# A change to a kernel

A Trainium2 kernel in raw Bass for eight cores. Each change is traced through the code before it is run; then its result is given, and at the end why.

## The inputs

From the reference program:

~~~python
D_MODEL = 1024
BATCH = 1
SEQ = 2048
DEPTH = 1
MIX_WIDTH = D_MODEL
CONV_WIDTH = MIX_WIDTH // 2
SSM_WIDTH = MIX_WIDTH - CONV_WIDTH
CONV_KERNEL = 31
SSM_GROUP = 16
SSM_GROUPS = SSM_WIDTH // SSM_GROUP
SSM_STATE = 64
IN_COLS = 2 * CONV_WIDTH + SSM_WIDTH
FFN_HIDDEN = ((8 * D_MODEL + 3 * 256 - 1) // (3 * 256)) * 256
DT_MIN = 1e-3
DT_MAX = 1e-1
NORM_EPS = 1e-6
kernel_name = "hybrid_conformer_s5_parallel_encoder"
_drawn_inputs = setup_inputs
def setup_inputs(seed: int = 0) -> dict:
    key = jax.random.key(seed)
    ks = jax.random.split(key, 24)
    f32 = jnp.float32
    L2 = (DEPTH, 2)
    def nrm(k, shape, scale):
        return jax.random.normal(k, shape, f32) * scale
    def gain(k, shape):
        return 1.0 + 0.05 * jax.random.normal(k, shape, f32)
    n_idx = jnp.arange(SSM_STATE, dtype=f32)
    a_im_base = jnp.broadcast_to(math.pi * n_idx, L2 + (SSM_GROUPS, SSM_STATE))
    return {
        "x": jax.random.normal(ks[0], (BATCH, SEQ, D_MODEL), f32),
        "mix_norm_pre": gain(ks[1], (DEPTH, D_MODEL)),
        "mix_norm_post": gain(ks[2], (DEPTH, D_MODEL)),
        "w_in": nrm(ks[3], (DEPTH, D_MODEL, IN_COLS), D_MODEL ** -0.5),
        "conv_dw_w": nrm(ks[4], (DEPTH, CONV_KERNEL, CONV_WIDTH), CONV_KERNEL ** -0.5),
        "conv_dw_b": nrm(ks[5], (DEPTH, CONV_WIDTH), 0.02),
        "conv_ln_g": gain(ks[6], (DEPTH, CONV_WIDTH)),
        "conv_ln_b": nrm(ks[7], (DEPTH, CONV_WIDTH), 0.02),
        "ssm_a_re": -0.5 + 0.01 * jax.random.normal(ks[8], L2 + (SSM_GROUPS, SSM_STATE), f32),
        "ssm_a_im": a_im_base + 0.01 * jax.random.normal(ks[9], L2 + (SSM_GROUPS, SSM_STATE), f32),
        "ssm_log_dt": jax.random.uniform(ks[10], L2 + (SSM_GROUPS,), f32, math.log(DT_MIN), math.log(DT_MAX)),
        "ssm_b_re": nrm(ks[11], L2 + (SSM_GROUPS, SSM_STATE, SSM_GROUP), (2 * SSM_GROUP) ** -0.5),
        "ssm_b_im": nrm(ks[12], L2 + (SSM_GROUPS, SSM_STATE, SSM_GROUP), (2 * SSM_GROUP) ** -0.5),
        "ssm_c_re": nrm(ks[13], L2 + (SSM_GROUPS, SSM_GROUP, SSM_STATE), (2 * SSM_STATE) ** -0.5),
        "ssm_c_im": nrm(ks[14], L2 + (SSM_GROUPS, SSM_GROUP, SSM_STATE), (2 * SSM_STATE) ** -0.5),
        "ssm_d": nrm(ks[15], (DEPTH, SSM_WIDTH), 1.0),
        "ssm_glu_w": nrm(ks[16], (DEPTH, SSM_WIDTH, SSM_WIDTH), SSM_WIDTH ** -0.5),
        "ssm_glu_b": nrm(ks[17], (DEPTH, SSM_WIDTH), 0.02),
        "w_out": nrm(ks[18], (DEPTH, MIX_WIDTH, D_MODEL), MIX_WIDTH ** -0.5),
        "ffn_norm_pre": gain(ks[19], (DEPTH, D_MODEL)),
        "ffn_norm_post": gain(ks[20], (DEPTH, D_MODEL)),
        "ffn_w_gate": nrm(ks[21], (DEPTH, D_MODEL, FFN_HIDDEN), D_MODEL ** -0.5),
        "ffn_w_up": nrm(ks[22], (DEPTH, D_MODEL, FFN_HIDDEN), D_MODEL ** -0.5),
        "ffn_w_down": nrm(ks[23], (DEPTH, FFN_HIDDEN, D_MODEL), FFN_HIDDEN ** -0.5),
    }
def setup_inputs(seed=0):
    import zlib
    import numpy as np
    out = dict(_drawn_inputs(seed))
    spreads = {}
    factors = {'conv_ln_b': 4.017,
     'ssm_a_re': 200.0,
     'ssm_glu_b': 8.0,
     'ssm_a_im': 34.608,
     'ssm_log_dt': 37.296,
     'ssm_b_re': 48.248,
     'ssm_b_im': 48.28,
     'ssm_c_re': 47.488,
     'ssm_c_im': 48.432}
    for name, (base, spread) in spreads.items():
        noise = np.random.default_rng([zlib.crc32(name.encode()), seed]).standard_normal(out[name].shape)
        drawn = base * np.exp(spread * noise) if base else spread * noise
        out[name] = __import__('jax').numpy.asarray(drawn.astype(out[name].dtype))
    for name, factor in factors.items():
        out[name] = (out[name] * factor).astype(out[name].dtype)
    return out
~~~

## The kernel

This version passes the check below. Parts that the changes do not touch are left out, as marked.

~~~python
import math
from contextlib import ExitStack
import concourse.bass as bass
from concourse import mybir
F32 = mybir.dt.float32
F32R = mybir.dt.float32r
I32 = mybir.dt.int32
ALU = mybir.AluOpType
ACT = mybir.ActivationFunctionType
P = 128
CORES = 8
EPS = 1e-6
MAGIC = 12582912.0
GROUPS, GROUP = 32, 16
CONV_TAPS = 31
CH = 8
GQ = 8
GR = 4
SUP = 32
RUN = 8
LEVELS = 5
# ... lines 22 to 38 stand in the diff
        t[n] for n in ("x_own", "x_columns", "x_rows", "x_units", "w_units"))
    out = t["out"]
    TOK, D = x_own.shape
    KD = D // P
    NT = TOK // P
    TAPS, CT = CONV_TAPS, D // 2 // P
    CW = CT * P
    G, H = GROUPS, GROUP
    NP_ = P // 2
    T = x_rows.shape[0]
    NC = T // CH
    OC = TOK // CH
    RC = NC - OC
    NSUP = RC // SUP
# ... lines 53 to 58 stand in the diff
    STEPS = NBLK * KD
    BC = UB // CH
    PAIR = 2 * BC
    ROUNDS = NBLK // 2 * G // GR
    UNITS = ROUNDS // 2
    assert CH * H == P and 2 * NP_ == P and OC == SUP and NSUP == CORES - 1 and KD == 8 and NT == 2
    W_U, W_VG, W_GLU, W_OUT_C, W_OUT_S = 0, 4, 12, 14, 18
# ... lines 66 to 71 left out
        return nc.dram_tensor(name, shape, F32, kind="Internal").ap()
    u_d = scratch("u_scratch", [NBLK, G, H, CH, BC])
    t_d = scratch("t_scratch", [QUARTERS, H, 2 * CH, GQ * H])
    with ExitStack() as ctx:
        def sb(name, shape, dt=F32, scope=ctx):
            return scope.enter_context(nc.sbuf_tensor(name, shape, dt))
        def sem(name):
            return ctx.enter_context(nc.semaphore(name))
        def sems(name, n):
            return [sem(f"{name}{i}") for i in range(n)]
        def over(*layouts):
            made, sizes = [], []
            for layout in layouts:
                size = 0
                with ExitStack() as scope:
                    for name, shape, *dt in layout:
                        made.append(scope.enter_context(nc.sbuf_tensor(name, shape, *(dt or [F32]))))
                        size += -(-math.prod(shape[1:]) // 8) * 8
                sizes.append(size)
            sb("under_" + layouts[0][0][0], [P, max(sizes)])
            return made
        ident = sb("ident", [P, P])
# ... lines 94 to 100 stand in the diff
        for n, w in SMALL:
            small[n] = cst[:, at:at + w]
            at += w
        lam_re, lam_im, ldt, g_mix, g_ffn, ln_g, ln_b, glu_b, conv_b, mask = (small[n] for n in (
# ... lines 105 to 110 stand in the diff
        part = sb("part", [P, 8])
        rstd = sb("rstd", [P, 16])
        ssq_b = sb("ssq_b", [P, NBLK, 4])
        std_b = sb("std_b", [P, NBLK, 4])
        rstd_b = sb("rstd_b", [P, NBLK, 4])
        epsc = sb("epsc", [P, 1])
        halfpi = sb("halfpi", [P, 1])
        fscope = ExitStack()
        hid_hi = sb("hid_hi", [P, FT, TOK], F32R, fscope)
        hid_lo = sb("hid_lo", [P, FT, TOK], F32R, fscope)
        act_t = sb("act_t", [P, 2, TOK], F32, fscope)
        x1_diag = sb("x1_diag", [P, NT, P], F32, fscope)
        tmp = sb("tmp", [P, NT, D], F32, fscope)
        fscope.close()
# ... lines 125 to 133 stand in the diff
        pf = sb("pf", [P, 2, G, CH])
        qr_t = sb("qr_t", [P, LEVELS + 1, G])
        qi_t = sb("qi_t", [P, LEVELS + 1, 2, G])
        ar_t = sb("ar_t", [P, G, RUN])
        ai_t = sb("ai_t", [P, 2, G, RUN])
        br_t = cst[:, 0:3 * G].rearrange("p (g n) -> p g n", n=OC // RUN - 1)
        pt = sb("pt", [P, GQ, H, CH])
        sup = sb("sup", [P, 2, G, NSUP])
        b_in, own_rstd, m_in, sg = over(
# ... lines 143 to 145 left out
        pv, pvi, pw, g12, t1, t2, chunk_pw, _, ci_t, cr_t, xb, z_ch = over(
# ... lines 147 to 149 left out
            [("xb", [P, NT, D]), ("z_ch", [P, CT, TOK])])
        g1, g2 = g12[:, 0:G * H], g12[:, G * H:2 * G * H]
        gg_even, bb, pe, s_sb, z_tok = over(
            [("gg_even", [P, 2, GQ, H, CH]), ("bb", [P, 2, G, H]), ("pe", [P, 2, G, CH])],
            [("s_sb", [P, 2, 2, GQ, PAIR])],
            [("z_tok", [P, G // GR, P])])
        gg = lambda q: (gg_even, gg_odd)[q % 2]
# ... lines 157 to 167 stand in the diff
        bank2 = lambda b: ps[:, b:b + 2, :].rearrange("p a n -> p (a n)")
        raw_landed = sems("raw_landed", RAW)
# ... lines 170 to 175 stand in the diff
        names = """table_loaded small_in w_first x_first consts_in ident_zero ident_ready pool_consts row_squares hid_up squares std_ready diag_made
# ... lines 177 to 183 stand in the diff
            xb_landed gp_in mixed_ready mix_std x1_std tmp_made rows_added x1_ready part_ready
            tp2_ready hi2_done lo2_done silu_h hid_made hid_hi_done down_ready ffn_std out_stored"""
        s = {n: sem(n) for n in names.split()}
        u_landed = sems("u_landed", 2)
# ... lines 188 to 201 left out
        def direct_done(i):
            slot = place["w", i] % RAW
# ... lines 204 to 209 left out
        def weights_of_u_used(kk):
            step = STEPS - KD + 2 * kk + 1
            return x_used[step % XR], step // XR + 1
# ... lines 213 to 217 left out
        def _(sp):
            def store_u(b):
                for m in range(CT):
                    sp.wait_ge(s["u_evac"], CT * b + m + 1)
                    sp.dma_start(u_d[b, m * GQ:(m + 1) * GQ].rearrange("g h j c -> (g h) (j c)"), u_st[:, m, :])\
                        .then_inc(s["u_stored"], 16)
            def load_u(unit):
                pair, q = divmod(unit, QUARTERS)
                sp.wait_ge(s["u_stored"], 16 * CT * 2 * (pair + 1))
                if unit >= 2:
                    sp.wait_ge(s["st_ready"], 4 * (unit - 1))
                for half in range(2):
                    sp.dma_start(u_sb[:, unit % 2, :, half * BC:(half + 1) * BC],
                                 u_d[2 * pair + half, q * GQ:(q + 1) * GQ].rearrange("g h j c -> (h j) g c"))\
                        .then_inc(u_landed[unit % 2], 16)
            def load_own_u():
                sp.dma_start(u_own[:], u_d[0, :, :, :, 0:OC].rearrange("g h j c -> (h j) g c"))\
                    .then_inc(s["u_own_in"], 16)
            def store_responses():
                sp.wait_ge(s["lf_done"], QUARTERS)
# ... lines 238 to 240 left out
                sp.wait_ge(s["t_stored"], 16 * QUARTERS)
# ... lines 242 to 244 left out
            def store_lag0():
                sp.wait_ge(s["l_evac"], 1)
                sp.wait_ge(s["t_placed"], 16 * QUARTERS)
                for q in range(QUARTERS):
                    sp.dma_start(t_d[q, :, CH - 1], l0[:, q].rearrange("p g n -> p (g n)"))\
                        .then_inc(s["lag0_stored"], 16)
            def load_toeplitz(q):
                sp.wait_ge(s["lag0_stored"], 16 * QUARTERS)
                if q:
                    sp.wait_ge(s["m_laid"], q)
                else:
                    sp.wait_ge(s["own_normed"], KD)
# ... lines 257 to 262 stand in the diff
                    sp.dma_start(xb[:, n, :], x_own[n * P:(n + 1) * P, :]).then_inc(s["xb_landed"], 16)
                sp.wait_ge(s["xy_laid"], 2 * QUARTERS)
                for gain, n in ((gp_mix, "mix_norm_post"), (gp_ffn, "ffn_norm_post")):
                    sp.dma_start(gain[:], t[n][0].partition_broadcast(P)).then_inc(s["gp_in"], 16)
            load = lambda to, of: sp.dma_start(to, of).then_inc(s["consts_in"], 16)
            def load_w(kk):
                sp.dma_start(w_s[:, kk, :], w_units[W_U + kk]).then_inc(w_landed[kk], 16)
            def load_out_c(k):
                slot = out_slot(k)
                sp.wait_ge(*weights_of_u_used(slot))
# ... lines 273 to 279 stand in the diff
                      ("x", 3): (lambda: load(b_in[:], t["s5_b"][:]), lambda: load(cc[:, 0:2], t["s5_c"][:]),
                                 lambda: load(dd[:].rearrange("p g h -> p (g h)"), t["s5_d"][:])),
                      ("x", 10): (lambda: store_u(0),), ("x", 13): (lambda: store_u(1), lambda: load_u(0), lambda: load_u(1)),
# ... lines 283 to 293 stand in the diff
            for n, (kind, i) in enumerate(stream):
                units = x_units if kind == "x" else w_units
                if n >= RAW:
                    sp.wait_ge(*freed(n - RAW))
                if n == 0:
                    sp.dma_start(raw[:, n, UB:D], units[i][:, UB:D]).then_inc(raw_landed[n], 16)
                else:
                    sp.dma_start(raw[:, n % RAW, :], units[i]).then_inc(raw_landed[n % RAW], 16)
                for piece in beside.get((kind, i), ()):
                    piece()
            for n in range(2 * NT):
                cols = slice(n % 2 * 512, (n % 2 + 1) * 512)
                sp.wait_ge(s["rows_added"], 2 * NT + n + 1)
                sp.dma_start(out[n // 2 * P:(n // 2 + 1) * P, cols], xb[:, n // 2, cols]).then_inc(s["out_stored"], 16)
            sp.wait_ge(s["out_stored"], 32 * NT)
# ... lines 309 to 324 left out
        def fold_unit(engine, link_, unit, b1, b2, levels):
# ... lines 326 to 329 left out
            if levels[0] == LEVELS - 1:
                engine.wait_ge(s["st_evac"], st_evacs(2 * unit + 1, 1))
            for level in levels:
                half = n << level
                cur, prev = runs[:, :, :, SUP * n - half:], runs[:, :, :, SUP * n - 2 * half:SUP * n - half]
                of = lambda a: a.rearrange("p a g n -> p a (g n)")[:, :, 0:GQ * half]\
# ... lines 336 to 354 left out
        def low_part(engine, i):
            n = place["w", i]
            engine.wait_ge(whi_done[i % RING], splits(i))
# ... lines 358 to 374 left out
        def _(pool):
# ... lines 376 to 475 left out
            chunk_powers()
            pool.sem_inc(s["powers_made"], 1)
# ... lines 478 to 483 stand in the diff
            pool.wait_ge(s["lrstd_ready"], 1)
            pool.wait_ge(s["dev_done"], CT)
            for k in range(CT):
                pool.wait_ge(s["sq_done"], k + 1)
                pool.tensor_tensor(cv[:, k, :], cv[:, k, :], ln_rstd, ALU.mult).then_inc(s["norm_done"], 1)
# ... lines 489 to 493 left out
        def _(act):
            def scale_w(n):
                i, cols = n // 2, slice(n % 2 * UB, (n % 2 + 1) * UB)
# ... lines 497 to 500 left out
                act.activation(w_hi[:, i, cols], w_s[:, i, cols], ACT.Copy).then_inc(whi_done[i], 1)
            def split_hi(i):
                n = place["w", i]
                act.wait_ge(raw_landed[n % RAW], 16 * (n // RAW + 1))
                act.wait_ge(*done(i - RING))
                act.activation(w_hi[:, i % RING, :], raw[:, n % RAW, :], ACT.Copy).then_inc(whi_done[i % RING], 1)
# ... lines 507 to 527 left out
            def copy_bc(i):
                act.wait_ge(s["bc_ready"], i + 1)
                if i:
                    act.wait_ge(s["u_evac"], CT * i)
                act.activation(rstd_bc[:], ps[:, 4, :], ACT.Copy).then_inc(s["bc_copied"], 1)
            def evacuate_u(b, tiles=range(CT)):
                if b:
                    act.wait_ge(s["u_stored"], 16 * CT * b)
                for m in tiles:
# ... lines 537 to 541 left out
                    act.activation(u_st[:, m, :], ps[:, m, :], ACT.Copy).then_inc(s["u_raw"], 1)
            def evacuate_e(q):
                for r in range(4):
                    act.wait_ge(s["et_ready"], 4 * q + r + 1)
                    g0 = GQ * q + 4 * (r % 2)
                    act.activation(ef[:, r // 2, g0:g0 + 4, :], ps[:, 6 + r % 2, :].rearrange("p (g n) -> p g n", g=4),
                                   ACT.Copy).then_inc(s["e_evac"], 1)
# ... lines 549 to 559 left out
            def evacuate_states(r):
                unit = r // 2
                if r == 0:
                    act.wait_ge(s["l_ready"], QUARTERS)
                    act.wait_ge(s["et_ready"], 4 * QUARTERS)
                if unit >= 2:
                    act.wait_ge(s["folded"], unit - 1)
                gs = slice(GR * (r % 2), GR * (r % 2) + GR)
                g_own = slice(GR * r, GR * r + GR)
                first = OC if r < ROUNDS // 2 else 0
                for ri in range(2):
                    act.wait_ge(s["st_ready"], 2 * r + ri + 1)
                    v = ps[:, 6 + ri, :].rearrange("p (g c) -> p g c", g=GR)
                    to = s_sb[:, unit % 2, ri, gs, 0:PAIR - first]\
                        .rearrange("p g (w m) -> p g m w", w=SUP)
                    far = v[:, :, first:PAIR].rearrange("p g (m w) -> p g m w", w=SUP)
                    act.activation(to[0:NP_], far[0:NP_], ACT.Copy).then_inc(s["st_evac"], 1)
                    act.activation(to[NP_:P, :, ::-1, ::-1], far[NP_:P], ACT.Copy).then_inc(s["st_evac"], 1)
                    if first:
                        act.activation(sw[0:NP_, ri, g_own, 1:OC + 1], v[0:NP_, :, 0:OC], ACT.Copy)\
                            .then_inc(s["st_evac"], 1)
                        act.activation(sw[NP_:P, ri, g_own, OC:0:-1], v[NP_:P, :, 0:OC], ACT.Copy)\
                            .then_inc(s["st_evac"], 1)
# ... lines 583 to 589 left out
            def load_columns():
                act.wait_ge(s["squares"], 4 * NBLK)
# ... lines 592 to 594 left out
            def load_table(func, col):
                act.activation(std[:, col:col + 1], epsc[:, 0:1], func).then_inc(s["table_loaded"], 1)
# ... lines 597 to 624 left out
            evacuate_states(7)
            def gate_conv(m):
                i = W_VG + 2 * m + 1
                act.wait_ge(*direct_done(i))
                if m >= 2:
                    act.wait_ge(s["c_done"], m - 1)
                act.activation(sig[:, m % 2, :], ps[:, 2 * (m % 2) + 1, 0:CIN], ACT.Sigmoid)\
# ... lines 632 to 685 stand in the diff
            for half in range(2):
                act.wait_ge(s["y_ready"], half + 1)
                act.activation(z_tok[:, 4 * half:4 * half + 4, :].rearrange("p r n -> p (r n)"), ps[:, 4 + half, :],
                               ACT.Gelu_apprx_tanh).then_inc(s["z_done"], 1)
# ... lines 690 to 700 stand in the diff
                act.activation(sg[:, k, :], ps[:, 4 + k // 2, (k % 2) * TOK:(k % 2 + 1) * TOK], ACT.Sigmoid,
                               bias=glu_b[:, k:k + 1]).then_inc(s["gate_done"], 1)
            load_table(ACT.Sqrt, 14)
            for i in (W_FFN, W_FFN + 1):
                split_hi(i)
            def rms_of_product(n, col, bank, before, ready, made):
                for a in range(2):
                    act.wait_ge(*made[a])
# ... lines 709 to 712 left out
                act.activation(std[:, col:col + 1], ssq[:, 2 * col + 1:2 * col + 2], ACT.Sqrt, bias=part[:, col:col + 1],
                               scale=1.0 / D).then_inc(s[ready], 1)
# ... lines 715 to 726 left out
            for k in range(KD):
# ... lines 728 to 731 left out
                act.activation(t_hi[:, k, 0:TOK], ps[:, 4 + k % 4, k // 4 * TOK:(k // 4 + 1) * TOK], ACT.Copy,
                               scale=g_ffn[:, k:k + 1])\
                    .then_inc(s["hi2_done"], 1)
            for m in range(FT):
# ... lines 736 to 739 left out
                act.activation(act_t[:, m % 2, :], ps[:, 2 * (m % 2), 0:TOK], ACT.Silu).then_inc(s["silu_h"], 1)
# ... lines 741 to 749 left out
        def _(v):
            made = [0]
            def link(ins, wait=True):
                made[0] += 1
                ins.then_inc(s["dve_chain"], 1)
                if wait:
                    v.wait_ge(s["dve_chain"], made[0])
# ... lines 757 to 782 left out
            def low_w(n):
                i, cols = n // 2, slice(n % 2 * UB, (n % 2 + 1) * UB)
# ... lines 785 to 906 left out
                    v.tensor_tensor(u_st[:, m, :], u_st[:, m, :], rstd_bc[:], ALU.mult).then_inc(s["u_evac"], 1)
# ... lines 908 to 929 left out
            def fold_rest(unit):
                sum_unit(v, link, unit, t1[:], t2[:])
                v.sem_inc(s["folded"], 1)
            def scan_runs(steps):
                v.wait_ge(s["st_evac"], st_evacs(ROUNDS // 2 - 1, 1))
# ... lines 935 to 947 left out
            def scan_quarter(q):
# ... lines 949 to 982 left out
                for ri in range(2):
                    link(v.tensor_tensor(to[:, ri], to[:, ri], b1[:, ri], ALU.add), ri == 1)
                v.sem_inc(s["scanned"], 1)
            def gate_conv(m):
                v.wait_ge(s["sig_done"], m + 1)
                v.tensor_tensor(cin[:, m, :], ps[:, 2 * (m % 2), 0:CIN], sig[:, m % 2, :], ALU.mult)\
                    .then_inc(s["c_done"], 1)
# ... lines 990 to 995 stand in the diff
            discretise_3()
            low_w(5)
# ... lines 998 to 1065 left out
            fold(5)
            fold_rest(5)
            scan_quarter(1)
# ... lines 1069 to 1082 stand in the diff
            for k in range(CT):
                v.wait_ge(s["gate_done"], k + 1)
                v.wait_ge(s["z_placed"], 2)
                v.tensor_tensor(sg[:, k, :], sg[:, k, :], z_ch[:, k, :], ALU.mult).then_inc(s["s_done"], 1)
            def residual(n, col, bank, gain, before, ready, last=False):
                halves = [slice(a * 512, (a + 1) * 512) for a in range(2)]
# ... lines 1089 to 1100 left out
                for a, cols in enumerate(halves):
# ... lines 1102 to 1104 left out
                    v.scalar_tensor_tensor(out=xb[:, n, cols], in0=tmp[:, n, cols], scalar=rstd[:, col:col + 1],
                                           in1=xb[:, n, cols], op0=ALU.mult, op1=ALU.add).then_inc(s["rows_added"], 1)
# ... lines 1107 to 1132 left out
        def _(pe_):
# ... lines 1134 to 1141 left out
            def weight_ready(i):
                pe_.wait_ge(split_done[i % RING], splits(i))
# ... lines 1144 to 1186 left out
            def project_u(n):
# ... lines 1188 to 1192 left out
                for m in range(CT):
                    if kd == 0 and b:
                        pe_.wait_ge(s["u_raw"], CT * (b - 1) + m + 1)
                    cols = u_cols(kd, m)
# ... lines 1197 to 1201 left out
            def send_rstd(i):
                pe_.wait_ge(s["diag_made"], 4 * (i + 1))
                if i:
                    pe_.wait_ge(s["bc_copied"], i)
# ... lines 1206 to 1219 left out
            def chunk_states(r):
                unit = r // 2
                q, g0 = unit % QUARTERS, GR * (r % 2)
                pe_.wait_ge(u_landed[unit % 2], 32 * (unit // 2 + 1))
                pe_.wait_ge(s["e_evac"], 4 * QUARTERS)
                for ri in range(2):
                    if r:
                        pe_.wait_ge(s["st_evac"], st_evacs(r - 1, ri))
                    for n in range(GR):
                        last = pe_.matmul(ps[:, 6 + ri, n * PAIR:(n + 1) * PAIR], ef[:, ri, GQ * q + g0 + n, :],
                                          u_sb[:, unit % 2, g0 + n, :], start=True, stop=True)
                    last.then_inc(s["st_ready"], 1)
# ... lines 1232 to 1243 left out
            def project(i, bank, cols, ready=None):
# ... lines 1245 to 1247 left out
                for k in range(KD):
                    if ready:
                        ready(k)
                    last = split_product(ps[:, bank, 0:cols], (wh[:, k], wl[:, k]),
                                         (t_hi[:, k, 0:cols], t_lo[:, k, 0:cols]), True, k == 0, k == KD - 1)
                last.then_inc(used[i % RING], 1)
            def project_columns(i, bank, first):
                direct_ready(i)
                w = raw[:, place["w", i] % RAW, :].rearrange("p (k m) -> p k m", k=KD)
                for k in range(KD):
                    if first:
# ... lines 1259 to 1292 stand in the diff
                    halves = by_halves and n == NT - 1
                    steps = sorted(((a, j) for j in range(len(units)) for a in range(2)),
                                   key=lambda step: step if halves else step[::-1])
                    for a, j in steps:
# ... lines 1297 to 1301 left out
                        cols = slice(a * 512, (a + 1) * 512)
# ... lines 1303 to 1306 left out
                        if n == NT - 1 and a == 1:
                            last.then_inc(used[i % RING], 1)
# ... lines 1309 to 1311 left out
            def conv_rows(k):
                pe_.wait_ge(c_landed[k], 16)
                pe_.wait_ge(s["silu_done"], k + 1)
                for n in range(NT):
                    for a in range(2):
                        last = pe_.matmul(ps[:, 2 * n + a, :], cv[:, k, n * P:(n + 1) * P], w_c[:, out_slot(k), a * 512:(a + 1) * 512],
                                          start=k == 0, stop=False)
                last.then_inc(s["conv_rows_done"], 1)
# ... lines 1320 to 1332 left out
            pe_.wait_ge(s["st_evac"], st_evacs(ROUNDS - 1, 1))
            pe_.wait_ge(s["u_own_in"], 16)
            def y_round(r):
                q = r // 2
                pe_.wait_ge(s["xy_laid"], 2 * (q + 1))
                pe_.wait_ge(s["f_ready"], q + 1)
                pe_.wait_ge(s["m_laid"], q + 1)
                place_, g0 = f_at[q]
                quad = lambda n: ps[OC * n:OC * (n + 1), 4 + r // 4, r % 4 * P:(r % 4 + 1) * P]
                for n in range(GR):
                    pe_.matmul(quad(n), u_own[:, GR * r + n, :], m_sb[:, GR * r + n, :], start=True, stop=False)
                for ri in range(2):
                    for n in range(GR):
                        g = GR * r + n
                        last = pe_.matmul(quad(n), x_y[:, ri, g, :], place_[:, ri, g0 + g % GQ, :], start=False,
                                          stop=ri == 1)
                if r % 4 == 3:
                    last.then_inc(s["y_ready"], 1)
            def transpose_z():
                pe_.wait_ge(s["z_done"], 2)
                z = z_tok[:].rearrange("p r (h j) -> p j (r h)", j=CH)
                for j in range(CH):
# ... lines 1355 to 1374 stand in the diff
                i = W_GLU + m // 2
                direct_ready(i)
                w = raw[:, place["w", i] % RAW, :].rearrange("p (k m) -> p k m", k=CT)
                outs = slice((m % 2) * P, (m % 2 + 1) * P)
                for k in range(CT):
                    if m == 0 and k == 0:
                        pe_.wait_ge(s["z_placed"], 2)
# ... lines 1382 to 1389 stand in the diff
                for bank in range(4):
                    for k in (bank, bank + 4):
                        at = k // 4 * TOK + n * P
# ... lines 1393 to 1399 left out
            for m in range(FT):
                if m >= 2:
                    pe_.wait_ge(s["hid_made"], m - 1)
                for w in range(2):
                    project(W_FFN + 2 * m + w, 2 * (m % 2) + w, TOK, (lambda k: pe_.wait_ge(s["lo2_done"], k + 1)) if m == 0 and w == 0 else None)
# ... lines 1405 to 1409 left out
def kernel(**inputs):
# ... lines 1411 to 1413 left out
    x = np.ascontiguousarray(inputs["x"])[0]
# ... lines 1415 to 1417 left out
    layer = lambda n: np.asarray(inputs[n])[0]
    states = lambda a: np.moveaxis(a, 2, 1).reshape(P, *a.shape[1:2], *a.shape[3:])
# ... lines 1420 to 1426 stand in the diff
    arrays = {"s5_b": np.stack([states(layer("ssm_b_re")), states(layer("ssm_b_im"))], 1),
              "s5_c": np.stack([states(layer(n).swapaxes(2, 3)) for n in ("ssm_c_re", "ssm_c_im")], 1),
              "s5_d": np.tile(layer("ssm_d"), (GROUP, 1)),
              "mix_norm_post": np.asarray(inputs["mix_norm_post"]),
              "ffn_norm_post": np.asarray(inputs["ffn_norm_post"])}
    arrays = {n: np.ascontiguousarray(a) for n, a in arrays.items()}
# ... lines 1433 to 1476 left out
~~~

## The check

Each version is built for the chip and then run in the instruction-level simulator with its race detector on. The run must end, and the outputs must be finite and agree with the reference within bounds. A version can fail by a data race, a semaphore race, a deadlock, NaN or inf, wrong values, a read of memory that it has not written, or a refusal by the build. The simulator fills memory that was never written with NaN and refuses most reads of bytes that still belong to an earlier tile.

## Change 1, to the kernel above

~~~diff
--- before.py
+++ after.py
@@ -22,17 +22,16 @@
 HALO = 16
 UB = 512
 RAW, RING, XR = 4, 4, 4
-DR = 4
+SH, SPAN, SLOTS = 4, 284, 3
 E_AT = (12, 15, 18, 21)
 ROUND_AT = {22: 0, 23: 1, 24: 2, 25: 3, 26: 4, 28: 5, 30: 6}
 ROWS_AT = (7, 8, 9, 11, 12, 13, 14, 15, 16, 18, 19, 21, 22, 23, 24, 25)
 BC_AT = (9, 15, 23, 27)
 WARM, WARM_X1 = 10, 9
-TAP_CUTS = (0, 3, 8, 13, 18)
 HALF, HSIN, HABS, HCOS = 6, 7, 8, 18
 SMALL = [("a_re", GROUPS), ("a_im", GROUPS), ("log_dt", GROUPS), ("mix_norm_pre", 8), ("ffn_norm_pre", 8),
          ("conv_ln_g", 4), ("conv_ln_b", 4), ("ssm_glu_b", 4), ("conv_dw_b", 4), ("carry_mask", CORES - 1),
-         ("conv_dw_w", 4 * CONV_TAPS)]
+         ("conv_dw_w", P)]
 N_SMALL = sum(w for _, w in SMALL)
 def hybrid_encoder(nc, t):
     x_own, x_columns, x_rows, x_units, w_units = (
@@ -53,6 +52,9 @@
     NBLK = T // UB
     CIN = TOK + 2 * HALO
     TAP0 = HALO - TAPS // 2
+    LANES = P // SH
+    STRIDES = -(-TAPS // SH)
+    assert SPAN == TOK + SH * (STRIDES - 1) and TAP0 + SH - 1 + SPAN <= CIN
     FT = t["ffn_w_gate_shape"][2] // P
     QUARTERS = G // GQ
     XPB = KD // 2
@@ -94,7 +96,8 @@
         mean_w = sb("mean_w", [P, P])
         raw = sb("raw", [P, RAW, D])
         w_hi, w_c = over([("w_hi", [P, RING, D], F32R)], [("w_c", [P, CT, D])])
-        w_lo, w_s = over([("w_lo", [P, RING, D], F32R)], [("w_s", [P, XPB, D])])
+        w_lo, w_s, cin_sh = over([("w_lo", [P, RING, D], F32R)], [("w_s", [P, XPB, D])],
+                                 [("cin_sh", [P, SLOTS, SH, SPAN])])
         cst = sb("cst", [P, N_SMALL])
         at = 0
         small = {}
@@ -105,6 +108,7 @@
             "a_re", "a_im", "log_dt", "mix_norm_pre", "ffn_norm_pre", "conv_ln_g", "conv_ln_b", "ssm_glu_b",
             "conv_dw_b", "carry_mask"))
         conv_w = small["conv_dw_w"].rearrange("p (c k) -> p c k", c=CT)
+        lane = sb("lane", [P, LANES])
         cc = sb("cc", [P, 3, G, H])
         ssq = sb("ssq", [P, 16])
         std = sb("std", [P, 16])
@@ -125,9 +129,10 @@
         ef = sb("ef", [P, 2, G, P])
         f_sb, gg_odd, ccq = over([("f_sb", [P, 2, 2 * GQ, P])],
                                  [("gg_odd", [P, 2, GQ, H, CH]), ("ccq", [P, 2, G, 2, H])])
-        dd, rstd_bc, rstd_diag, turned, lf, l0, m_sb = over(
+        dd, rstd_bc, rstd_diag, turned, lf, l0, taps, m_sb = over(
             [("dd", [H, G, H]), ("rstd_bc", [P, UB]), ("rstd_diag", [P, 4, P]), ("turned", [P, 2, P]),
              ("lf", [P, QUARTERS, 2, GQ, H]), ("l0", [H, QUARTERS, GQ, H])],
+            [("taps", [P, CT, STRIDES * SH, LANES])],
             [("m_sb", [P, G, P])])
         f_at = [(f_sb, 0), (f_sb, GQ), (ef, 0), (ef, GQ)]
         u_own = sb("u_own", [P, G, OC])
@@ -157,11 +162,12 @@
         u_sb = sb("u_sb", [P, 2, GQ, PAIR])
         rows, x_cols, cin, cv, sig = over([("rows", [P, 2, D])], [("x_cols", [P, KD, CIN])],
                                           [("cin", [P, CT, CIN]), ("cv", [P, CT, TOK]), ("sig", [P, 2, CIN])])
-        x_hi, x_lo, power_tmp, bi_t, _, u_st, t_hi, t_lo, diag, cols, x_y = over(
+        x_hi, x_lo, power_tmp, bi_t, _, u_st, t_hi, t_lo, cols, x_y = over(
             [("x_hi", [P, XR, UB], F32R), ("x_lo", [P, XR, UB], F32R),
              ("power_tmp", [P, 2, P]), ("bi_t", [P, 2, G, OC // RUN - 1]), ("beside_t", [P, 64]), ("u_st", [P, CT, UB])],
-            [("t_hi", [P, KD, CIN], F32R), ("t_lo", [P, KD, CIN], F32R), ("diag", [P, DR, CT, P])],
+            [("t_hi", [P, KD, TOK], F32R), ("t_lo", [P, KD, TOK], F32R)],
             [("cols", [P, KD, CIN]), ("x_y", [P, 2, G, OC])])
+        sq = cin[:, :, 0:TOK]
         ln_std, ln_mean, ln_rstd = sig[:, 0, 0:TOK], sig[:, 1, 0:TOK], sig[:, 1, 0:TOK]
         z_by_j = z_ch[:].rearrange("p k (c j) -> p j k c", j=CH)
         ps = ctx.enter_context(nc.psum_tensor("ps", [P, 8, 512], F32))
@@ -170,6 +176,7 @@
         raw_used = sems("raw_used", RAW)
         w_landed = sems("w_landed", XPB)
         c_landed = sems("c_landed", CT)
+        shifted = sems("shifted", SLOTS)
         whi_done, split_done, used = sems("whi_done", RING), sems("split_done", RING), sems("used", RING)
         x_hi_done, x_lo_done, x_used = sems("x_hi_done", XR), sems("x_lo_done", XR), sems("x_used", XR)
         rows_landed = sems("rows_landed", 2)
@@ -177,7 +184,7 @@
             bc_ready bc_copied u_ready u_raw u_evac u_stored dve_chain act_chain angle_ready trig_ready scaled_done
             gg_made et_ready e_evac cq_zero cq_ready l_ready l_raw lt_ready lf_done lag0_ready l_evac t_stored t_placed lag0_stored
             m_landed m_laid columns_in own_rstd own_normed
-            u_own_in st_ready st_evac folded sig_done c_done diag_ready diag_used conv_pe conv_done mean_ready mean_copied
+            u_own_in st_ready st_evac folded sig_done c_done lane_ready taps_laid conv_pe conv_done mean_ready mean_copied
             dev_done conv_rows_done ssm_rows_done
             sq_done var_ready lstd_ready lrstd_ready norm_done silu_done step_powers pool_chain powers_made scanned xy_laid f_ready
             y_ready z_done zt_ready z_placed glu_ready gate_done s_done
@@ -257,6 +264,15 @@
                 for j in range(CH):
                     sp.dma_start(m_in[:, j], t_d[q, :, CH - 1 - j:2 * CH - 1 - j].rearrange("h j n -> h j n"))\
                         .then_inc(s["m_landed"], 16)
+            def shift_columns(c):
+                sp.wait_ge(s["c_done"], c + 1)
+                if c >= SLOTS:
+                    sp.wait_ge(s["conv_pe"], c - SLOTS + 1)
+                for by in range(SH):
+                    for q in range(SH):
+                        sp.dma_start(cin_sh[by * LANES:(by + 1) * LANES, c % SLOTS, q, :],
+                                     cin[q * LANES:(q + 1) * LANES, c, TAP0 + by:TAP0 + by + SPAN])\
+                            .then_inc(shifted[c % SLOTS], 16)
             def load_residual():
                 sp.wait_ge(s["scanned"], QUARTERS)
                 for n in range(NT):
@@ -273,7 +289,7 @@
                 sp.dma_start(w_c[:, slot, :], w_units[W_OUT_C + k]).then_inc(c_landed[k], 16)
             def load_out_s(k):
                 slot = out_slot(k)
-                sp.wait_ge(*weights_of_u_used(slot))
+                sp.wait_ge(s["conv_pe"], CT)
                 sp.dma_start(w_s[:, slot, :], w_units[W_OUT_S + k]).then_inc(w_landed[slot], 16)
             beside = {("x", 0): (lambda: load_w(1),), ("x", 1): (lambda: load_w(2),),
                       ("x", 2): (lambda: load_w(3),),
@@ -283,11 +299,13 @@
                       ("x", 15): (lambda: load_u(2), lambda: store_u(2)), ("w", 4): (lambda: load_u(3),),
                       ("w", 6): (load_own_u, store_responses),
                       ("w", 7): (store_lag0, lambda: store_u(3), lambda: load_u(4), lambda: load_u(5)),
-                      ("w", 12): (lambda: load_u(6), lambda: load_out_c(0)), ("w", 13): (lambda: load_out_c(1),),
-                      ("w", 22): (lambda: load_out_c(2),),
-                      ("w", 23): (lambda: load_toeplitz(0), lambda: load_out_c(3), lambda: load_toeplitz(1), lambda: load_u(7),
-                                  *(lambda k=k: load_out_s(k) for k in range(CT)), lambda: load_toeplitz(2),
-                                  lambda: load_toeplitz(3), load_residual)}
+                      ("w", 10): (lambda: shift_columns(0),), ("w", 11): (lambda: shift_columns(1),),
+                      ("w", 12): (lambda: load_u(6), lambda: load_out_c(0)),
+                      ("w", 13): (lambda: shift_columns(2), lambda: load_out_c(1)),
+                      ("w", 22): (lambda: load_out_c(2), lambda: load_u(7)),
+                      ("w", 23): (lambda: shift_columns(3), lambda: load_toeplitz(0), lambda: load_out_c(3),
+                                  lambda: load_toeplitz(1), *(lambda k=k: load_out_s(k) for k in range(CT)),
+                                  lambda: load_toeplitz(2), lambda: load_toeplitz(3), load_residual)}
             sp.dma_start(w_s[:, 0, 0:UB], w_units[W_U][:, 0:UB]).then_inc(s["w_first"], 16)
             sp.dma_start(raw[:, 0, 0:UB], x_units[0][:, 0:UB]).then_inc(s["x_first"], 16)
             sp.dma_start(w_s[:, 0, UB:D], w_units[W_U][:, UB:D]).then_inc(w_landed[0], 16)
@@ -478,6 +496,13 @@
             start_powers()
             carry_powers()
             pool.sem_inc(s["powers_made"], 1)
+            pool.wait_ge(s["lane_ready"], 1)
+            pool.wait_ge(s["lag0_stored"], 16 * QUARTERS)
+            pool.wait_ge(s["u_evac"], CT * NBLK)
+            shape = [P, STRIDES * SH, LANES]
+            for c in range(CT):
+                pool.tensor_tensor(taps[:, c], conv_w[:, c].unsqueeze(2).broadcast_to(shape),
+                                   lane[:].unsqueeze(1).broadcast_to(shape), ALU.mult).then_inc(s["taps_laid"], 1)
             pool.wait_ge(s["mean_copied"], 1)
             for k in range(CT):
                 pool.tensor_tensor(cv[:, k, :], cv[:, k, :], ln_mean, ALU.subtract).then_inc(s["dev_done"], 1)
@@ -632,54 +657,54 @@
                     .then_inc(s["sig_done"], 1)
             def lay_m(q):
                 if q == 0:
-                    act.wait_ge(s["u_evac"], CT * NBLK)
-                    act.wait_ge(s["lag0_stored"], 16 * QUARTERS)
+                    act.wait_ge(s["conv_pe"], CT)
                 act.wait_ge(s["m_landed"], 16 * CH * (q + 1))
                 act.activation(m_sb[:, GQ * q:GQ * q + GQ, :].rearrange("p g (h j) -> p g h j", j=CH),
                                m_in[:].rearrange("p j (g h) -> p g h j", g=GQ), ACT.Copy).then_inc(s["m_laid"], 1)
-            def diagonals(taps):
-                for k in taps:
-                    if k >= DR:
-                        act.wait_ge(s["diag_used"], k - DR + 1)
-                    for c in range(CT):
-                        act.activation(diag[:, k % DR, c], ident[:], ACT.Copy, scale=conv_w[:, c, k:k + 1])\
-                            .then_inc(s["diag_ready"], 1)
+            def evacuate_conv(c):
+                act.wait_ge(s["conv_pe"], c + 1)
+                act.activation(cv[:, c, :], ps[:, 4 + c % 2, 0:TOK], ACT.Identity,
+                               bias=conv_b[:, c:c + 1]).then_inc(s["conv_done"], 1)
             def lay_xy(q):
                 gs = slice(GQ * q, GQ * q + GQ)
                 act.wait_ge(s["scanned"], q + 1)
                 act.activation(x_y[0:NP_, :, gs, :], sw[0:NP_, :, gs, 0:OC], ACT.Copy).then_inc(s["xy_laid"], 1)
                 act.activation(x_y[NP_:P, :, gs, :], sw[NP_:P, :, gs, OC - 1::-1], ACT.Copy).then_inc(s["xy_laid"], 1)
-            cuts = (0, *TAP_CUTS, TAPS)
-            for m in range(CT):
-                gate_conv(m)
-                if m:
-                    evacuate_states(7 + m)
-                if m == CT - 1:
-                    act.wait_ge(s["u_stored"], 16 * CT * NBLK)
-                    diagonals(range(0, DR))
-            ahead = [DR, *(cut + DR for cut in TAP_CUTS)]
-            for n in range(len(TAP_CUTS)):
-                diagonals(range(ahead[n], ahead[n + 1]))
-                evacuate_states(11 + n)
-                if n % 2 == 0:
-                    lay_m(n // 2)
-            diagonals(range(ahead[-1], TAPS))
-            lay_m(QUARTERS - 1)
-            lay_xy(0)
-            lay_xy(1)
-            act.wait_ge(s["conv_pe"], 1)
-            for c in range(CT):
-                act.activation(cv[:, c, :], ps[:, c, 0:TOK], ACT.Identity, bias=conv_b[:, c:c + 1])\
-                    .then_inc(s["conv_done"], 1)
+            gate_conv(0)
+            evacuate_states(8)
+            gate_conv(1)
+            evacuate_states(9)
+            evacuate_states(10)
+            gate_conv(2)
+            evacuate_conv(0)
+            evacuate_states(11)
+            evacuate_conv(1)
+            gate_conv(3)
+            evacuate_states(12)
+            evacuate_conv(2)
+            evacuate_states(13)
+            evacuate_conv(3)
             load_table(ACT.Sqrt, 9)
             act.wait_ge(s["mean_ready"], 1)
-            act.activation(ln_mean, ps[:, 7, 0:TOK], ACT.Copy).then_inc(s["mean_copied"], 1)
-            act.wait_ge(s["m_laid"], QUARTERS)
+            act.activation(ln_mean, ps[:, 0, 0:TOK], ACT.Copy).then_inc(s["mean_copied"], 1)
             for k in range(CT):
                 act.wait_ge(s["dev_done"], k + 1)
-                act.activation(sg[:, k, :], cv[:, k, :], ACT.Square).then_inc(s["sq_done"], 1)
+                act.activation(sq[:, k, :], cv[:, k, :], ACT.Square).then_inc(s["sq_done"], 1)
             act.wait_ge(s["var_ready"], 1)
-            act.activation(ln_std, ps[:, 7, TOK:2 * TOK], ACT.Sqrt, bias=epsc[:, 0:1]).then_inc(s["lstd_ready"], 1)
+            act.activation(ln_std, ps[:, 0, TOK:2 * TOK], ACT.Sqrt, bias=epsc[:, 0:1]).then_inc(s["lstd_ready"], 1)
+            evacuate_states(14)
+            lay_m(0)
+            evacuate_states(15)
+            lay_xy(0)
+            lay_m(1)
+            load_table(ACT.Silu, 10)
+            for k in range(CT):
+                act.wait_ge(s["norm_done"], k + 1)
+                act.activation(cv[:, k, :], cv[:, k, :], ACT.Silu, scale=ln_g[:, k:k + 1], bias=ln_b[:, k:k + 1])\
+                    .then_inc(s["silu_done"], 1)
+            lay_m(2)
+            lay_xy(1)
+            lay_m(3)
             load_table(ACT.Gelu_apprx_tanh, 11)
             lay_xy(2)
             lay_xy(3)
@@ -690,11 +715,6 @@
             act.wait_ge(s["zt_ready"], 1)
             act.activation(z_by_j[:, 0:CH // 2], ps[:, 6, :].rearrange("p (j k c) -> p j k c", j=CH // 2, k=CT),
                            ACT.Copy).then_inc(s["z_placed"], 1)
-            load_table(ACT.Silu, 10)
-            for k in range(CT):
-                act.wait_ge(s["norm_done"], k + 1)
-                act.activation(cv[:, k, :], cv[:, k, :], ACT.Silu, scale=ln_g[:, k:k + 1], bias=ln_b[:, k:k + 1])\
-                    .then_inc(s["silu_done"], 1)
             load_table(ACT.Sigmoid, 12)
             for k in range(CT):
                 act.wait_ge(s["glu_ready"], 2 * (k // 2) + 2)
@@ -990,6 +1010,8 @@
             v.wait_ge(s["pool_consts"], 3)
             v.wait_ge(s["ident_ready"], 1)
             v.wait_ge(s["small_in"], 16)
+            v.tensor_reduce(lane[:], ident[:].rearrange("p (b n) -> p n b", b=SH), mybir.AxisListType.X, ALU.add)\
+                .then_inc(s["lane_ready"], 1)
             discretise_1()
             v.wait_ge(s["consts_in"], 48)
             discretise_2()
@@ -1069,14 +1091,14 @@
             output_matrices(2, 1)
             fold(6)
             fold_rest(6)
+            v.wait_ge(s["lstd_ready"], 1)
+            v.reciprocal(ln_rstd, ln_std).then_inc(s["lrstd_ready"], 1)
             output_matrices(3, 0)
             output_matrices(3, 1)
             scan_quarter(2)
             fold(7)
             fold_rest(7)
             scan_quarter(3)
-            v.wait_ge(s["lstd_ready"], 1)
-            v.reciprocal(ln_rstd, ln_std).then_inc(s["lrstd_ready"], 1)
             v.wait_ge(s["zt_ready"], 2)
             v.tensor_copy(z_by_j[:, CH // 2:CH], ps[:, 7, :].rearrange("p (j k c) -> p j k c", j=CH // 2, k=CT))\
                 .then_inc(s["z_placed"], 1)
@@ -1259,34 +1281,57 @@
                         pe_.wait_ge(s["own_normed"], k + 1)
                     last = pe_.matmul(ps[:, bank, 0:CIN], w[:, k], cols[:, k, :], start=k == 0, stop=k == KD - 1)
                 last.then_inc(direct_done(i)[0], 1)
-            def value_gate(m):
+            def value_gate(m, w):
                 if m >= 2:
                     pe_.wait_ge(s["c_done"], m - 1)
                 elif m == 1:
                     pe_.wait_ge(s["u_raw"], CT * NBLK)
                 elif m == 0:
                     pe_.wait_ge(s["u_raw"], CT * (NBLK - 1) + 2)
-                for w in range(2):
-                    project_columns(W_VG + 2 * m + w, 2 * (m % 2) + w, m == 0 and w == 0)
-            def convolve(taps):
-                for k in taps:
-                    if k == 0:
-                        pe_.wait_ge(s["c_done"], CT)
-                    pe_.wait_ge(s["diag_ready"], CT * (k + 1))
-                    for c in range(CT):
-                        last = pe_.matmul(ps[:, c, 0:TOK], diag[:, k % DR, c], cin[:, c, TAP0 + k:TAP0 + k + TOK],
-                                          start=k == 0, stop=k == TAPS - 1)
-                    last.then_inc(s["conv_pe" if k == TAPS - 1 else "diag_used"], 1)
+                project_columns(W_VG + 2 * m + w, 2 * (m % 2) + w, m == 0 and w == 0)
+            def convolve(c):
+                if c == 0:
+                    pe_.wait_ge(s["bc_copied"], NBLK)
+                    pe_.wait_ge(s["l_evac"], 1)
+                elif c >= 2:
+                    pe_.wait_ge(s["conv_done"], c - 1)
+                pe_.wait_ge(s["taps_laid"], c + 1)
+                pe_.wait_ge(shifted[c % SLOTS], 16 * SH * SH * (c // SLOTS + 1))
+                for j in range(STRIDES):
+                    for q in range(SH):
+                        last = pe_.matmul(ps[q * LANES:(q + 1) * LANES, 4 + c % 2, 0:TOK],
+                                          taps[:, c, j * SH + q, :], cin_sh[:, c % SLOTS, q, SH * j:SH * j + TOK],
+                                          start=j == 0, stop=j == STRIDES - 1)
+                last.then_inc(s["conv_pe"], 1)
+            def moments(of, cols, done_, made):
+                for k in range(CT):
+                    pe_.wait_ge(done_, k + 1)
+                    last = pe_.matmul(ps[:, 0, cols], mean_w[:], of(k), start=k == 0, stop=k == CT - 1)
+                last.then_inc(made, 1)
             chunk_states(7)
-            for m in range(CT):
-                value_gate(m)
-                if m:
-                    chunk_states(7 + m)
-            cuts = (0, *TAP_CUTS, TAPS)
-            for n in range(len(TAP_CUTS)):
-                convolve(range(cuts[n], cuts[n + 1]))
-                chunk_states(11 + n)
-            convolve(range(cuts[-2], TAPS))
+            for w in range(2):
+                value_gate(0, w)
+            value_gate(1, 0)
+            chunk_states(8)
+            value_gate(1, 1)
+            chunk_states(9)
+            value_gate(2, 0)
+            chunk_states(10)
+            value_gate(2, 1)
+            convolve(0)
+            chunk_states(11)
+            value_gate(3, 0)
+            convolve(1)
+            value_gate(3, 1)
+            chunk_states(12)
+            convolve(2)
+            chunk_states(13)
+            convolve(3)
+            pe_.wait_ge(s["c_done"], CT)
+            moments(lambda k: cv[:, k, :], slice(0, TOK), s["conv_done"], s["mean_ready"])
+            chunk_states(14)
+            moments(lambda k: sq[:, k, :], slice(TOK, 2 * TOK), s["sq_done"], s["var_ready"])
+            chunk_states(15)
             def rows_product(units, first, total, base, act_of, ready, tile_made, by_halves=False):
                 for n in range(NT):
                     toks = slice(n * P, (n + 1) * P)
@@ -1355,20 +1400,10 @@
                     last = pe_.transpose(ps[:, 6 + j // 4, j % 4 * P:(j % 4 + 1) * P], z[:, j], ident[:])
                     if j % 4 == 3:
                         last.then_inc(s["zt_ready"], 1)
-            pe_.wait_ge(s["bc_copied"], NBLK)
-            pe_.wait_ge(s["l_evac"], 1)
             for k in range(CT):
-                pe_.wait_ge(s["conv_done"], k + 1)
-                last = pe_.matmul(ps[:, 7, 0:TOK], mean_w[:], cv[:, k, :], start=k == 0, stop=k == CT - 1)
-            last.then_inc(s["mean_ready"], 1)
-            for r in range(4):
-                y_round(r)
-            for k in range(CT):
-                pe_.wait_ge(s["sq_done"], k + 1)
-                last = pe_.matmul(ps[:, 7, TOK:2 * TOK], mean_w[:], sg[:, k, :], start=k == 0, stop=k == CT - 1)
-            last.then_inc(s["var_ready"], 1)
-            pe_.wait_ge(s["lstd_ready"], 1)
-            for r in range(4, G // GR):
+                conv_rows(k)
+            pe_.wait_ge(s["conv_done"], CT)
+            for r in range(G // GR):
                 y_round(r)
             transpose_z()
             for m in range(CT):
@@ -1382,8 +1417,6 @@
                     last = pe_.matmul(ps[:, 4 + m // 2, (m % 2) * TOK:(m % 2 + 1) * TOK], w[:, k, outs], z_ch[:, k, :],
                                       start=k == 0, stop=k == CT - 1)
                 last.then_inc(s["glu_ready"], 1)
-            for k in range(CT):
-                conv_rows(k)
             ssm_rows()
             for n in range(NT):
                 pe_.wait_ge(s["x1_ready"], n + 1)
@@ -1420,7 +1453,8 @@
     channels = lambda a: a.reshape(-1, P).T
     small = {"a_re": states(layer("ssm_a_re")), "a_im": states(layer("ssm_a_im")),
              "log_dt": np.repeat(layer("ssm_log_dt"), P // 2, 0),
-             "conv_dw_w": layer("conv_dw_w").T.reshape(-1, P, CONV_TAPS).transpose(1, 0, 2).reshape(P, -1)}
+             "conv_dw_w": np.pad(layer("conv_dw_w"), ((0, -CONV_TAPS % SH), (0, 0)))
+             .reshape(-(-CONV_TAPS // SH), SH, -1, SH, P // SH).transpose(1, 4, 2, 0, 3).reshape(P, -1)}
     quads = np.arange(GROUPS * GROUP).reshape(GROUPS // GR, GR, GROUP).swapaxes(0, 1).reshape(-1)
     for n in ("mix_norm_pre", "ffn_norm_pre", "conv_ln_g", "conv_ln_b", "ssm_glu_b", "conv_dw_b"):
         small[n] = channels(layer(n)[quads] if n == "ssm_glu_b" else layer(n))
~~~

### Trace

1. Hunks in order.
- Constants: `DR` and `TAP_CUTS` go; `SH, SPAN, SLOTS = 4, 284, 3`; `conv_dw_w` becomes 128 wide.
- `LANES` = 32, `STRIDES` = 8, plus an assert.
- `cin_sh` laid over `w_lo`/`w_s`; new `lane`; `taps` laid over `m_sb` and dd/rstd_bc/rstd_diag/turned/lf/l0.
- `t_hi`/`t_lo` shrink to TOK, `diag` goes, `sq` is a view of `cin`.
- Semaphores: `shifted[3]`, `lane_ready`, `taps_laid` replace the diag pair.
- SP: `shift_columns`, `load_out_s` waits on `conv_pe`, `load_u(7)` moves to w22.
- Pool builds `taps`; ACT reordered; DVE builds `lane` and its reciprocal moves up.
- PE: `convolve(c)` in banks 4 and 5, `moments` in bank 0, `conv_rows` earlier. Host packs taps anew.

2. Sizes. `cin_sh` is 3·4·284 = 3408 floats against 4096. `taps` is 4·32·32 = 4096, equal to `m_sb`. The x_hi family stays at 6656, since `u_st` ends there. Growth is 32 + 4 floats per partition. The assert gives 284 = 256 + 28 and 1 + 3 + 284 = 288 = CIN, so the last shifted read ends exactly at the end of `cin`.

3. Is the arithmetic the same convolution? Host: taps padded to 32 rows, reshaped [j, by, c, q, l] and transposed to [by, l, c, j, q]. Partition by·32+l, column 4j+q holds tap 4j+by of channel 128c+32q+l. `lane[p, n]` sums ident over b, so it is 1 where p mod 32 = n. `cin_sh[by*32+l, slot, q, t]` is `cin[32q+l, c, 1+by+t]`. The matmul at offset 4j gives, in partitions 32q.., the sum over by of tap 4j+by times `cin[..., 1+4j+by+t]`. That matches `TAP0 + k`. Tap 31 multiplies by a zero weight and reads column 287 at most, which `gate_conv` wrote. The sum is right.

4. PSUM flags. Each q writes its own 32-partition quadrant, `start=j == 0`. The Trainium skill's PSUM page states that a first matmul clears bits over the bank times the quadrants written, so the four interleaved groups do not clear each other. Output starts of 0/32/64/96 suit column tiles, and `y_round` already uses that form in fp32.

5. Bank reuse. Bank 4 held the rstd broadcast; `convolve(0)` waits `bc_copied` NBLK and `l_evac` 1, the waits formerly in front of the mean. c=2 waits `conv_done` 1, c=3 waits 2, so bank 4 or 5 is read out first. `y_round` follows `conv_done` CT. Bank 0: PE waits `c_done` CT before the mean; the variance matmul waits `sq_done`, behind `dev_done` and `mean_copied`; `conv_rows(0)` waits `silu_done`, behind ACT's read of the variance. Banks 0 to 3 then stay with `conv_rows` and `ssm_rows`; between them only banks 4 to 7 are written.

6. `cin_sh` bytes. Could a shift DMA overwrite weights still in use by the u projection? `shift_columns(0)` waits `c_done` 1, which follows `value_gate(0)`, queued on PE behind all u matmuls; the PSUM page says matmuls complete in program order. c=3 refills slot 0 after `conv_pe` 1. Each fill is 16 DMAs of 16, i.e. 256; PE waits 256 for c=0 and 512 for c=3, and the second fill cannot start until PE passed the first wait, so increments do not mix. `load_out_s` waits `conv_pe` 4, after all reads of `cin_sh`.

7. `taps` bytes. Pool waits `u_evac` 16 (rstd_bc, and rstd_diag through the broadcast) and `lag0_stored` 64 (l0, and lf through `t_placed`). These are the waits `lay_m(0)` lost. `lay_m(0)` now waits `conv_pe` 4, so it overwrites taps only after their last read. Pool reads `lane` after `lane_ready`, which follows DVE's `small_in` wait, so `conv_w` has landed too. The conv columns lie beyond the first 96 columns `br_t` takes.

8. `sq` in `cin`: ACT writes it after `dev_done`, behind `mean_ready`, behind all four `conv_pe`, so shifts have read `cin`. `ln_mean` and `ln_rstd` share `sig[:, 1]`; the reciprocal waits `lstd_ready`, which needs `sq_done` 4 and so all subtractions. `ln_mean` overwrites the last sigmoid after PE's `c_done` 4 wait.

9. The dropped `u_stored` wait protected `diag`, which lay on `u_st`. `t_lo` now covers floats 2048 to 4095, meeting part of `cols` and `x_y`, both finished before the feed-forward part. Nothing else needed that wait in the printed lines.

10. SP against PE. The direct stream runs w4..w13, then w22, w23, each with four raw slots. w10 needs w6 freed (`value_gate(1, 0)`); shift 0 needs `c_done` 1. w11 needs `value_gate(1, 1)`, after chunk 8, whose unit 4 was loaded at w7. w12 needs w8; `load_u(6)` needs `st_ready` 20, rounds 0..9, issued before `value_gate(2, 0)`. w13 needs w9; shift 2 needs `c_done` 3, for which ACT passes evacuation 10. w22 needs w10 freed by `value_gate(3, 0)`; `load_u(7)` needs 24, through round 11, already issued. w23 needs w11, then shift 3. `convolve(1)` sits before `value_gate(3, 1)` and of the shifts needs only shift 1, at w11. No cycle appears.

11. Late part. PE: mean, chunk 14, variance, chunk 15. ACT: mean copy, squares, `ln_std`, evacuations 14 and 15. Chunk 14 needs evacuation 13, earlier on ACT; chunk 15 needs 14, after `var_ready`. Toeplitz 1 waits `m_laid` 1, and `lay_m(0)` does not need it. Silu waits on DVE's reciprocal, behind `fold_rest(6)`, which needs rounds 12 and 13 only. `lay_xy(0)` and `lay_xy(1)` need scans of quarters 0 and 1; quarter 1 is printed before `fold(6)`. `conv_rows(3)` needs w_c 3, issued before Toeplitz 1. It closes.

12. DVE in the middle. ACT now does `gate_conv(1)` after evacuation 8 (`folded` 3) and `gate_conv(2)` after evacuation 10 (`folded` 4). Does DVE fold unit 3 before its `gate_conv(2)`? Those lines are left out. The same holds for Pool's work before `powers_made`. This is the residual deadlock risk.

13. Operand legality: Pool's multiply uses SBUF only, with step-0 broadcasts; DVE's reduce is along the free axis; the SBUF-to-SBUF DMAs take partitions from dim 0.

14. Weighing: no fault found in the printed lines. The riskiest new access is the shift DMA into `cin_sh` over live weights, closed by `sp.wait_ge(s["c_done"], c + 1)` and the `conv_pe` waits. What remains is engine order in unseen DVE code. The forecast is that the version passes.

Verdict before the run: it passes the check (chance of passing: 76 in 100).

### Result

The version passed the check. It also gave the right result on a Trainium2 chip.

## Why change 1 passed

A near version failed with a data race:

~~~text
PsumBankConflict: PSUM bank conflict (core 0): PE WRITE(ps) and the earlier Activation READ(ps) both use PSUM bank 4, partitions 0-31, and nothing orders them: the earlier instruction is Activation instruction #206 and engine PE is only synchronized with Activation instructions through #204.
Prior Instruction I-1241 : ACT Activation wait:S[conv_pe]>=1 out=[dt.float32@cv_set:[[1024, 128], [1, 256]]] in=[dt.float32@ps_set+2048:[[4096, 128], [1, 256]], dt.float32@cst_set+124:[[263, 128], [1, 1]], 1, 0] func=ActivationFunctionType.Identity  update:S[conv_done]++1
[cut]
~~~

From that version to this one:

~~~diff
--- before.py
+++ after.py
@@ -664,5 +664,5 @@
             def evacuate_conv(c):
                 act.wait_ge(s["conv_pe"], c + 1)
-                act.activation(cv[:, c, :], ps[:, 4 + c // 2, c % 2 * TOK:(c % 2 + 1) * TOK], ACT.Identity,
+                act.activation(cv[:, c, :], ps[:, 4 + c % 2, 0:TOK], ACT.Identity,
                                bias=conv_b[:, c:c + 1]).then_inc(s["conv_done"], 1)
             def lay_xy(q):
@@ -1294,9 +1294,11 @@
                     pe_.wait_ge(s["bc_copied"], NBLK)
                     pe_.wait_ge(s["l_evac"], 1)
+                elif c >= 2:
+                    pe_.wait_ge(s["conv_done"], c - 1)
                 pe_.wait_ge(s["taps_laid"], c + 1)
                 pe_.wait_ge(shifted[c % SLOTS], 16 * SH * SH * (c // SLOTS + 1))
                 for j in range(STRIDES):
                     for q in range(SH):
-                        last = pe_.matmul(ps[q * LANES:(q + 1) * LANES, 4 + c // 2, c % 2 * TOK:(c % 2 + 1) * TOK],
+                        last = pe_.matmul(ps[q * LANES:(q + 1) * LANES, 4 + c % 2, 0:TOK],
                                           taps[:, c, j * SH + q, :], cin_sh[:, c % SLOTS, q, SH * j:SH * j + TOK],
                                           start=j == 0, stop=j == STRIDES - 1)
~~~

`convolve` fills PSUM on PE while ACT empties an earlier tile, so the riskiest spot is the bank each tile shares. In the passing version tile c sits in bank `4 + c % 2`: tiles 0 and 2 in bank 4, tiles 1 and 3 in bank 5. Adjacent tiles therefore differ in bank, and a bank is refilled only after `pe_.wait_ge(s["conv_done"], c - 1)`: 1 for tile 2, 2 for tile 3.

The near version used `4 + c // 2` with column halves and had no such wait. Tiles 0 and 1 shared bank 4. The message's ACT read starts at `ps_set+2048`, that is 4 · 512, column 0, under `conv_pe>=1`: tile 0's evacuation. The PE write in bank 4, partitions 0-31, is likely tile 1's q = 0 matmul; the message gives no id for it. PE was synchronized only through ACT #204, and the read is #206. Disjoint columns do not help. The Trainium skill's PSUM page makes bank × quadrant the unit and says the chip raises an error instead of arbitrating. The near version on a chip: not run.

Later writers of banks 4 and 5 follow `pe_.wait_ge(s["conv_done"], CT)`, and `convolve(0)` waits for `bc_copied` and `l_evac`.

The trace in hindsight. Step 5 decided it: it put tiles in alternate banks and recounted the `conv_done` waits as 1 and 2, the very lines the near version lacks. Step 14 ranked the `cin_sh` shift as riskiest, yet the bank order was closed as well. Step 12 rested on left-out DVE and Pool lines; the completed run settles its deadlock doubt for this version. Step 7's claim about `lf` through `t_placed` and step 6's "queued on PE behind all u matmuls" also lean partly on left-out lines, and the pass shows no race there.

To carry over. When a PE loop is changed to fill PSUM tiles that another engine empties as it goes, list the bank × quadrant of each tile and find the wait between each read and PE's next write there; disjoint columns of one bank need that wait too.
